# A change to a kernel

A Trainium2 kernel in raw Bass. Each change is traced through the code before it is run; then its result is given, and at the end why.

## The inputs

From the reference program:

~~~python
D_MODEL = 1024
BATCH = 1
SEQ = 1024
DEPTH = 1
DEC_BATCH = 8
DEC_SEQ = 1
PAST_LEN = 2048
PAGE_SIZE = 128
MIX_WIDTH = D_MODEL
MLA_WIDTH = D_MODEL // 2
GLA_WIDTH = MIX_WIDTH - MLA_WIDTH
MLA_HEADS = 4
MLA_V = MLA_WIDTH // MLA_HEADS
MLA_NOPE = 128
MLA_ROPE = 64
Q_RANK = (3 * D_MODEL) // 8
KV_RANK = D_MODEL // 4
MLA_SCALE = (MLA_NOPE + MLA_ROPE) ** -0.5
ROPE_THETA = 10000.0
Q_BLOCK = 128
GLA_HEADS = 4
GLA_DV = GLA_WIDTH // GLA_HEADS
GLA_DK = GLA_DV // 2
GATE_RANK = 16
GATE_TAU = 16.0
GLA_CHUNK = 64
D_FF = 4 * D_MODEL
ALPHA = (2.0 * DEPTH) ** 0.25
BETA = (8.0 * DEPTH) ** -0.25
EPS = 1e-5
IN_SIZES = (Q_RANK, KV_RANK, MLA_ROPE, GLA_HEADS * GLA_DK, GLA_HEADS * GLA_DK,
            GLA_WIDTH, GATE_RANK, GLA_WIDTH)
IN_COLS = sum(IN_SIZES)
kernel_name = 'hymba_mla_gla_deepnorm_decode_step'
_drawn_inputs = setup_inputs
def setup_inputs(seed: int = 0) -> dict:
    key = jax.random.key(seed)
    ks = jax.random.split(key, 24)
    n_pages = PAST_LEN // PAGE_SIZE
    n_used = DEC_BATCH * n_pages
    n_phys = n_used + n_used // 4
    nrm = jax.random.normal
    f32 = jnp.float32
    L = DEPTH
    page_table = jax.random.permutation(ks[5], n_phys)[:n_used].reshape(DEC_BATCH, n_pages).astype(jnp.int32)
    return {
        'x_prompt': nrm(ks[0], (BATCH, SEQ, D_MODEL), f32),
        'x_sample': nrm(ks[1], (DEC_BATCH, DEC_SEQ, D_MODEL), f32),
        'cache_ckv': nrm(ks[2], (L, n_phys, PAGE_SIZE, KV_RANK), f32),
        'cache_krope': nrm(ks[3], (L, n_phys, PAGE_SIZE, MLA_ROPE), f32),
        'state_gla': 0.5 * nrm(ks[4], (L, DEC_BATCH, GLA_HEADS, GLA_DK, GLA_DV), f32),
        'page_table': page_table,
        'w_in': nrm(ks[6], (L, D_MODEL, IN_COLS), f32) * D_MODEL ** -0.5,
        'mla_q_norm': 1.0 + 0.02 * nrm(ks[7], (L, Q_RANK), f32),
        'mla_w_uq': nrm(ks[8], (L, Q_RANK, MLA_HEADS * (MLA_NOPE + MLA_ROPE)), f32) * Q_RANK ** -0.5,
        'mla_kv_norm': 1.0 + 0.02 * nrm(ks[9], (L, KV_RANK), f32),
        'mla_w_uk': nrm(ks[10], (L, KV_RANK, MLA_HEADS, MLA_NOPE), f32) * KV_RANK ** -0.5,
        'mla_w_uv': nrm(ks[11], (L, KV_RANK, MLA_HEADS, MLA_V), f32) * (BETA * KV_RANK ** -0.5),
        'gla_w_gate2': nrm(ks[12], (L, GATE_RANK, GLA_HEADS * GLA_DK), f32) * GATE_RANK ** -0.5,
        'gla_b_gate': 0.1 * nrm(ks[13], (L, GLA_HEADS * GLA_DK), f32),
        'gla_norm': 1.0 + 0.02 * nrm(ks[14], (L, GLA_DV), f32),
        'w_out': nrm(ks[15], (L, MIX_WIDTH, D_MODEL), f32) * (BETA * MIX_WIDTH ** -0.5),
        'ln1_g': 1.0 + 0.02 * nrm(ks[16], (L, D_MODEL), f32),
        'ln1_b': 0.02 * nrm(ks[17], (L, D_MODEL), f32),
        'mlp_w1': nrm(ks[18], (L, D_MODEL, D_FF), f32) * (BETA * D_MODEL ** -0.5),
        'mlp_w2': nrm(ks[19], (L, D_FF, D_MODEL), f32) * (BETA * D_FF ** -0.5),
        'ln2_g': 1.0 + 0.02 * nrm(ks[20], (L, D_MODEL), f32),
        'ln2_b': 0.02 * nrm(ks[21], (L, D_MODEL), f32),
    }
def setup_inputs(seed=0):
    import zlib
    import numpy as np
    out = dict(_drawn_inputs(seed))
    spreads = {}
    factors = {'cache_ckv': 7.721,
     'cache_krope': 8.0,
     'mla_q_norm': 8.0,
     'mla_w_uk': 2.968,
     'gla_norm': 25.905,
     'ln1_g': 7.692,
     'ln1_b': 7.842,
     'ln2_g': 8.718,
     'ln2_b': 8.11}
    for name, (base, spread) in spreads.items():
        noise = np.random.default_rng([zlib.crc32(name.encode()), seed]).standard_normal(out[name].shape)
        drawn = base * np.exp(spread * noise) if base else spread * noise
        out[name] = __import__('jax').numpy.asarray(drawn.astype(out[name].dtype))
    for name, factor in factors.items():
        out[name] = (out[name] * factor).astype(out[name].dtype)
    return out
~~~

## The kernel

This version passes the check below. Parts that the changes do not touch are left out, as marked.

~~~python
from contextlib import ExitStack
import concourse.bass as bass
from concourse import mybir
ALU = mybir.AluOpType
ACT = mybir.ActivationFunctionType
AX = mybir.AxisListType
F32 = mybir.dt.float32
F32R = mybir.dt.float32r
U32 = mybir.dt.uint32
I32 = mybir.dt.int32
P = 128
D = 1024
TP, NB = 1024, 8
T = TP + NB
BLK = T // 3
KD = D // P
TT = TP // P + 1
QR, KVR, ROPE, NOPE = 384, 256, 64, 128
HEADS, DK, DV, GR = 4, 64, 128, 16
CH = 64
NCH = TP // CH
PAST, PAGE = 2048, 128
PAGES = PAST // PAGE
# ... lines 24 to 35 left out
ROW_CQ, ROW_CKV, ROW_KR, ROW_GQ, ROW_GK, ROW_GV, ROW_GG = 0, 3, 5, 6, 8, 10, 14
# ... lines 37 to 47 left out
CONST_W = _at
def tok(t):
    return (t * P, P) if t < TP // P else (TP, NB)
def hymba_step(nc, a, out, scratch, zs, hvs, w2s):
    with ExitStack() as ctx:
        def sem(name):
            return ctx.enter_context(nc.semaphore(name))
        def sb(at, name, shape, dt=F32):
            assert at % 8 == 0, name
            with nc.sbuf_tensor(name + "_below", [P, at], F32):
                with nc.sbuf_tensor(name, shape, dt) as t:
                    return t
# ... lines 60 to 63 left out
        PERSIST = 8 + CONST_W + 40 + NB * PAGES
        mixT = sb(PERSIST, "mixT", [P, KD, T])
        AREA = PERSIST + KD * T
# ... lines 67 to 91 left out
            def wait(self, eng, key):
                eng.wait_ge(self.full_sem, self.full0 + self.at[key] + 1)
# ... lines 94 to 114 left out
        at = AREA
        xTh = sb(at, "xTh", [P, KD, T], F32R); at += KD * T
        xTl = sb(at, "xTl", [P, KD, T], F32R); at += KD * T
        xraw = sb(PERSIST, "x_T_raw", [P, KD, T])
# ... lines 119 to 152 left out
        GLA_IN = AREA + 28352
# ... lines 154 to 161 left out
        o_all = sb(PERSIST, "o_units", [P, NU, KVR])
        qb = sb(PERSIST + NU * KVR, "q_blocks", [P, NB, 4, 3, 32])
        pex = sb(PERSIST + 7168, "p_decode", [P, 2, PG * 32])
        pet = sb(PERSIST + 7680, "p_decode_T", [P, 2, PG, 32])
# ... lines 166 to 197 left out
        def load_pages(eng, u, dst, lo, done):
# ... lines 199 to 201 left out
            for j, page in enumerate(regs):
                src = a["pages"][bass.ds(page, 1)].rearrange("o p c -> (o p) c")[:, lo:lo + dst.shape[-1]]
                eng.dma_start(dst[:, u % 2, j, :], src).then_inc(done[u % 2], 16)
# ... lines 205 to 289 left out
        def act_project(act):
# ... lines 291 to 297 left out
            for m in range(ROW_GG):
# ... lines 299 to 303 left out
                if m <= ROW_KR:
                    dst = dcq[:, m, :] if m < ROW_CKV else dck[:, m - ROW_CKV, :] if m < ROW_KR else dkr[0:ROPE, :]
                    act.activation(dst, psum[0:min(M, ROPE) if m == ROW_KR else P, 3 * (m % 2) + 2, BLK - NB:BLK], ACT.Copy).then_inc(dc_done, 1)
# ... lines 307 to 521 left out
        def dve_decode(dve, p):
# ... lines 523 to 647 left out
            if p == UV_AT:
                key = ("uv",)
                gb.wait(dve, key)
                gb.free(dve.tensor_copy(mixT[:, 0:4, TP:T], gb.of(key)[:, 0:32].rearrange("p (h b) -> p h b", h=HEADS)), key)
# ... lines 652 to 693 left out
        kz = [mixT[0:NB, 1 + 2 * r, 0:TP].rearrange("p (b c) -> p b c", b=4) for r in range(2)]
        state = [mixT[:, 2 * r, 0:TP].rearrange("p (b f v) -> p b f v", b=4, f=2) for r in range(2)]
# ... lines 696 to 722 left out
        def sp_gla_v(sp, t):
            if t == 0:
                stored(sp, ROW_GG - 1), stored(sp, ROW_GG - 2)
                sp.dma_start(gs[:], scratch[ROW_GQ:ROW_GG, :, TP:T].rearrange("m p t -> p m t")).then_inc(gs_loaded, 16)
# ... lines 727 to 1049 left out
            o = gout[:, t0:t1].rearrange("p t (h v) -> p (t h) v", h=4)
            ins = dve.tensor_tensor(o, o, grs[:, 4 * t0:4 * t1].unsqueeze(2).broadcast_to([P, 4 * (t1 - t0), DV]), ALU.mult)
            if t1 in (NORM_A, 8):
                ins.then_inc(gon_done, 1)
        def gated(dve, t):
            key = ("gT", t)
            c = slice(t * P, (t + 1) * P)
            gb.wait(dve, key)
            if t == 0:
                dve.wait_ge(silu_done, 1)
                dve.wait_ge(proj_out, NT)
            gb.free(dve.scalar_tensor_tensor(mixT[:, 4:8, c], gb.of(key).rearrange("p (h c) -> p h c", h=4), cols[:, GN:GN + 1],
                                             mixT[:, 4:8, c], ALU.mult, ALU.mult), key)
        def dve_gla(dve):
            for s in range(SLOTS, SLOTS + 3):
                dve_slot(dve, s)
            dve_rstd_rms(dve, 0)
            dve.sem_inc(rk_done, 1)
            lo_of(dve, "wr"), lo_of(dve, "cq0")
            for s in range(SLOTS + 3, SLOTS + 6):
                dve_slot(dve, s)
            lo_of(dve, "cq1"), lo_of(dve, "cq2")
            gated(dve, 2), gated(dve, 3), gated(dve, 4)
            variance(dve, 1)
            dve_ckv_scaled(dve, 0), dve_ckv_scaled(dve, 1)
            rstd_gla(dve, 1)
            normed(dve, NORM_A, 8)
            dve.tensor_tensor(os_[:], os_[:], grs[:, 32:36].unsqueeze(2).broadcast_to([P, 4, DV]), ALU.mult).then_inc(osn_done, 1)
            for t in range(NORM_A, 8):
                gated(dve, t)
            gated_sample(dve)
        def gated_sample(dve):
            key = ("gTs",)
            gb.wait(dve, key)
            for f in range(2):
                g = mixT[:, 4 + 2 * f:6 + 2 * f, TP:T]
                o = gb.of(key)[:, 2 * P * f:2 * P * (f + 1)].rearrange("p (b d) -> p d b", d=32)[:, 0:2, :]
                ins = dve.scalar_tensor_tensor(g, o, cols[:, GN:GN + 1], g, ALU.mult, ALU.mult)
            gb.free(ins, key)
        def pool_gla(pool):
            dq.wait(pool, ("val", NU - 1))
            pool.memset(qt[:], 0.0).then_inc(gz_done, 1)
            pool.memset(kh[:], 0.0).then_inc(gz_done, 1)
            pool.memset(hist[:, 0], 0.0).then_inc(gz_done, 1)
            pool.memset(am[:], 0.0).then_inc(gz_done, 1)
            stored(pool, ROW_GG - 1), stored(pool, ROW_GG - 2)
            pool.memset(qd[:], 0.0).then_inc(gz_done, 1)
            pool.wait_ge(ks_done, 1)
            gb.wait(pool, ("oM",))
            for r in range(2):
                pool.tensor_tensor(kz[r], ks[:].unsqueeze(1).broadcast_to([NB, 4, 256]), ident[0:NB, 4 * r:4 * r + 4].unsqueeze(2).broadcast_to([NB, 4, 256]),
                                   ALU.mult).then_inc(kz_done, 1)
        def newton(dve, y, v, tmp):
            dlink(dve, dve.tensor_tensor(tmp, y, y, ALU.mult))
            dlink(dve, dve.scalar_tensor_tensor(tmp, tmp, -0.5, v, ALU.mult, ALU.mult))
            dlink(dve, dve.scalar_tensor_tensor(y, tmp, 1.5, y, ALU.add, ALU.mult))
        at = AREA
        cqh, cql = (sb(at + i * 3 * TP, f"cq_{n}", [P, 3, TP], F32R) for i, n in enumerate(("hi", "lo"))); at += 6 * TP
        ckh, ckl = (sb(at + i * 2 * TP, f"ckv_{n}", [P, 2, TP], F32R) for i, n in enumerate(("hi", "lo"))); at += 4 * TP
        krh, krl = (sb(at + i * TP, f"krope_{n}", [P, TP], F32R) for i, n in enumerate(("hi", "lo"))); at += 2 * TP
        qrs = sb(at, "qrope_stacked", [P, HEADS, TP], F32R)
        qrl = [sb(PERSIST + 2 * i * T, f"qrope_lo{i}", [P, TP], F32R) for i in range(2)]
        cqsq = sb(at, "cq_squares", [P, 3, TP]); at += 4 * TP
        V_AT = at
        vh, vl = (sb(at + i * 4096, f"v_{n}", [P, 8, 512], F32R) for i, n in enumerate(("hi", "lo"))); at += 8192
        LOOP_AT = at
        pth, ptl = (sb(at + i * 4096, f"pT_{n}", [P, 8, 512], F32R) for i, n in enumerate(("hi", "lo"))); at += 8192
        prow = sb(at, "p_rows", [P, 2, TP]); at += 2 * TP
        qo = [sb(at + i * TP, f"q_odd_{n}", [P, TP], F32R) for i, n in enumerate(("hi", "lo"))]; at += 2 * TP
        knh, knl = (sb(at + i * TP, f"kn_{n}", [P, TP], F32R) for i, n in enumerate(("hi", "lo"))); at += 2 * TP
# ... lines 1120 to 1125 stand in the diff
        stat = sb(at, "softmax_stats", [P, 4, 8]); at += 32
        rvar, rstdc, rtmp = (sb(at + 16 * i, n, [P, 2, 8]) for i, n in enumerate(("rms_var", "rms_rstd", "rms_tmp"))); at += 48
        rqs, nrqs = (sb(at + 8 * i, n, [P, 8]) for i, n in enumerate(("q_scale", "q_scale_negative"))); at += 16
        assert at <= 53200
        cqraw = sb(V_AT + 128, "cq_raw", [P, 3, TP])
        krd, krs = (sb(V_AT + 128 + n * TP, name, [P, TP]) for n, name in ((4, "krope_twice"), (5, "krope_swapped")))
        assert V_AT + 128 + 6 * TP <= STAGE_AT
        at = STAGE_AT + 2 * T
        assert V_AT + 8 * TP <= at
        ckraw = sb(at + T, "ckv_raw", [P, 2, TP]); at += T + 2 * TP
        wrraw = sb(at, "wqrope_raw", [P, 2, 3, P]); at += 768
        wrh, wrl = (sb(at + i * 768, f"wqrope_{n}", [P, 2, 3, P], F32R) for i, n in enumerate(("hi", "lo"))); at += 1536
        assert at <= GLA_IN + 16 * P
        xr = sb(GLA_IN + 16 * P, "q_rope_in", [P, 2, TP])
        ntmp = sb(GLA_IN + 16 * P + 2 * TP, "rope_tmp", [P, TP])
        cksq = [mixT[:, 1 + 2 * r, 0:TP] for r in range(2)]
        rope = [mixT[:, 1 + 2 * r, 0:TP] for r in range(2)]
        M_TASKS = [("bc", 0), ("bc", 1)]
        for pr in range(2):
            M_TASKS += [("qr", pr, 0), ("qr", pr, 1)] + [("nq",)] * pr + [("qs", pr, 0), ("qs", pr, 1)]
        M_TASKS += [("v", t) for t in range(8)]
        mb = Banks("mla_setup_bank", list(range(6)), M_TASKS)
        cq_loaded, ck_loaded = sem("mla_cq_loaded"), sem("mla_ckv_loaded")
        kr_loaded, KR_BASE, rope_loaded, ROPE_BASE, wr_loaded, WR_BASE = gr_loaded, 48, s_const, 32, duq_loaded, 32
        cksq_done, cqsq_done, cqsum_done, rv_done, rr_done, rk_done, rq_done = (sem("mla_" + n) for n in (
            "ckv_squares", "cq_squares", "cq_squares_summed", "rms_var", "rms_root", "rstd_k", "rstd_q"))
        mh_done, ml_done, cks_done, rows_stored, dnew_stored = (sem("mla_" + n) for n in ("hi", "lo", "ckv_scaled", "latent_stored", "new_latent_stored"))
        qs_stacked, QS_BASE = dnew_stored, 32
        kr_done, qx_done, qrope_done = sem("krope_done"), sem("qrope_in"), sem("qrope_done")
        C2 = [slice(b * 512, b * 512 + 512) for b in range(2)]
        SPLITS = ["wr", "cq0", "cq1", "cq2", "ck0", "ck1", "uv", "q0", "kr", "q1"] + [f"v{t}" for t in range(8)]
        def split_parts(name):
            if name == "wr":
                return wrh[:], wrl[:], wrraw[:], None
            if name == "uv":
                return wuvh[:], wuvl[:], uvd[:], None
            if name[:2] == "ck":
                k = int(name[2])
                return ckh[:, k], ckl[:, k], ckraw[:, k], None
            if name[:2] == "cq":
                k = int(name[2])
                return cqh[:, k], cql[:, k], cqraw[:, k], cols[:, QN + k:QN + k + 1]
            if name == "kr":
                return krh[:], krl[:], krd[:], None
            if name[0] == "q":
                i = int(name[1])
                return qrs[:, 2 * i], qrl[i][:], xr[:, i], None
            t = int(name[1])
            return vh[:, t], vl[:, t], mb.of(("v", t)), None
        def hi_of(act, name):
            h, _, s, g = split_parts(name)
            if name in ("q0", "q1"):
                i, hh = int(name[1]), half(1)
                act.activation(qrs[hh, 2 * i + 1], xr[hh, i], ACT.Copy)
            if g is None:
                act.activation(h, s, ACT.Copy).then_inc(mh_done, 1)
            else:
                act.activation(h, s, ACT.Copy, scale=g).then_inc(mh_done, 1)
        def lo_of(dve, name):
            h, l, s, g = split_parts(name)
            dve.wait_ge(mh_done, SPLITS.index(name) + 1)
            if g is None:
                ins = dve.tensor_tensor(l, s, h.bitcast(F32), ALU.subtract)
            else:
                ins = dve.scalar_tensor_tensor(l, s, g, h.bitcast(F32), ALU.mult, ALU.subtract)
            if name[0] == "v":
                mb.free(ins, ("v", int(name[1])))
            else:
                ins.then_inc(ml_done, 1)
        def split(eng, name):
            eng.wait_ge(ml_done, SPLITS.index(name) + 1)
        def passes(pe, o, pairs, stop=True, start=True):
            n = 3 * len(pairs)
            for i, (w, x) in enumerate((w, x) for (wh, wl), (xh, xl) in pairs for w, x in ((wh, xh), (wh, xl), (wl, xh))):
                mm = pe.matmul(o, w, x, start=(start and i == 0), stop=(stop and i == n - 1))
            return mm
# ... lines 1202 to 1205 left out
        def sp_ckv_in(sp):
            gb.read(sp, ("uv",))
            sp.wait_ge(dnew_stored, 32)
            sp.dma_start(ckraw[:], scratch[ROW_CKV:ROW_CKV + 2, :, 0:TP].rearrange("m p t -> p m t")).then_inc(ck_loaded, 16)
        def sp_heads_in(sp):
            sp.wait_ge(winl_done, NT)
            sp.wait_ge(proj_mm, NT - 1)
            sp.dma_start(cqraw[:], scratch[ROW_CQ:ROW_CQ + 3, :, 0:TP].rearrange("m p t -> p m t")).then_inc(cq_loaded, 16)
            for i in range(2):
                sp.dma_start(krd[ROPE * i:ROPE * i + ROPE, :], scratch[ROW_KR, 0:ROPE, 0:TP]).then_inc(kr_loaded, 16)
# ... lines 1216 to 1224 left out
            for i in range(2):
                sp.dma_start(rope[i], r[:, i, 0:TP]).then_inc(rope_loaded, 16)
        def sp_mla_in(sp):
            sp.wait_ge(proj_mm, NT)
            for i in range(2):
                for j in range(2):
                    sp.dma_start(krs[ROPE * i + 32 * j:ROPE * i + 32 * j + 32, :],
                                 scratch[ROW_KR, 32 * (1 - j):32 * (1 - j) + 32, 0:TP]).then_inc(kr_loaded, 16)
# ... lines 1233 to 1237 left out
            for i in range(2):
                if i:
                    sp.wait_ge(qs_stacked, QS_BASE + 32)
                split(sp, f"q{i}")
                sp.dma_start(qrs[half(0), 2 * i + 1].bitcast(F32), qrl[i][half(1), :].bitcast(F32)).then_inc(qs_stacked, 16)
                sp.dma_start(qrs[half(1), 2 * i].bitcast(F32), qrl[i][half(0), :].bitcast(F32)).then_inc(qs_stacked, 16)
# ... lines 1244 to 1255 left out
        def pe_rope_in(pe, pr):
            for b in range(2):
                mb.begin(pe, ("qr", pr, b))
                mb.full(passes(pe, mb.of(("qr", pr, b)), [((wrh[:, pr, k], wrl[:, pr, k]), (cqh[:, k, C2[b]], cql[:, k, C2[b]])) for k in range(3)]))
        def pe_rope_swap(pe, pr):
            for b in range(2):
                mb.begin(pe, ("qs", pr, b))
                pe.wait_ge(qx_done, 2 * pr + b + 1)
                mb.full(pe.matmul(mb.of(("qs", pr, b)), const("swap"), xr[:, pr, C2[b]], start=True, stop=True))
        def pe_mla_in(pe):
            pe.wait_ge(proj_out, NT)
            pe.wait_ge(rk_done, 1)
            for b in range(2):
                mb.begin(pe, ("bc", b))
                for j in range(4):
                    t = 4 * b + j
                    mm = pe.matmul(mb.of(("bc", b))[:, j * P:(j + 1) * P], rstdc[:, 0, t:t + 1].broadcast_to([P, P]), ident, start=True, stop=True)
                mb.full(mm)
            split(pe, "cq2")
            pe_rope_in(pe, 0)
            for t in range(NORM_A, 8):
                pe_gla_task(pe, ("gT", t))
            pe_gla_task(pe, ("gTs",))
            pe_rope_swap(pe, 0)
            pe_rope_in(pe, 1)
            mb.begin(pe, ("nq",))
            pe.wait_ge(cqsum_done, 2)
            mb.full(pe_norm_sums(pe, mb.of(("nq",)), cqsq[:, 0]))
            pe_rope_swap(pe, 1)
            gb.read(pe, ("gT", 7)), gb.read(pe, ("gTs",))
            split(pe, "ck1")
            pe_qk(pe, -1)
            split(pe, "uv")
            for t in range(8):
                mb.begin(pe, ("v", t))
                c = slice(t * P, (t + 1) * P)
                mb.full(passes(pe, mb.of(("v", t)), [((ckh[:, k, c], ckl[:, k, c]), (wuvh[:, k], wuvl[:, k])) for k in range(2)]))
        def act_root_rms(act, i):
            act.wait_ge(rv_done, i + 1)
            act.activation(rstdc[:, i, :], rvar[:, i, :], ACT.Abs_reciprocal_sqrt).then_inc(rr_done, 1)
        def act_mla_in(act):
            for k in range(2):
                act.wait_ge(cks_done, k + 1)
                hi_of(act, f"ck{k}")
            for k in range(3):
                act.activation(cqsq[:, k], cqraw[:, k], ACT.Square).then_inc(cqsq_done, 1)
            for b in range(2):
                rope_evacuate(act, 0, b)
            head_hi(act, 0)
            gb.wait(act, ("gT", 7))
            hi_of(act, "uv")
            for b in range(2):
                rope_evacuate(act, 1, b)
            act.wait_ge(qrope_done, 1)
            mb.wait(act, ("nq",))
            hi_of(act, "q0")
            act_root_rms(act, 1)
            act.wait_ge(gst_stored, 80)
            act_head_part(act, ("q", 0, 0))
            act_head_part(act, ("q", 0, 1))
            act.wait_ge(kr_done, 1)
            hi_of(act, "kr")
            act_head_part(act, ("k", 0, 0))
            act_head_part(act, ("k", 0, 1))
            act.wait_ge(qrope_done, 2)
            hi_of(act, "q1")
            act.wait_ge(rows_stored, 32)
            for t in range(8):
                mb.wait(act, ("v", t))
                hi_of(act, f"v{t}")
        def rope_evacuate(act, pr, b):
            mb.wait(act, ("qr", pr, b))
            mb.free(act.activation(xr[:, pr, C2[b]], mb.of(("qr", pr, b)), ACT.Copy), ("qr", pr, b))
            mb.read(act, ("qr", pr, b))
            act.sem_inc(qx_done, 1)
# ... lines 1331 to 1337 stand in the diff
            dve.tensor_tensor(wql[:], wqraw[:], wqh[:].bitcast(F32), ALU.subtract).then_inc(wh_lo, 1)
        def dve_var_rms(dve, i, bank, key, n):
            bank.wait(dve, key)
            bank.free(dve.tensor_scalar(rvar[:, i, :], bank.of(key)[:, 0:8], 1.0 / n, EPS, ALU.mult, ALU.add), key)
            bank.read(dve, key)
            dve.sem_inc(rv_done, 1)
        def dve_rstd_rms(dve, i):
            dve.wait_ge(rr_done, i + 1)
            newton(dve, rstdc[:, i], rvar[:, i], rtmp[:, i])
            newton(dve, rstdc[:, i], rvar[:, i], rtmp[:, i])
        def dve_ckv_scaled(dve, k):
            for b in range(2):
                mb.wait(dve, ("bc", b))
                ins = dve.scalar_tensor_tensor(ckraw[:, k, C2[b]], ckraw[:, k, C2[b]], cols[:, KVN + k:KVN + k + 1], mb.of(("bc", b)), ALU.mult, ALU.mult)
                if k == 1:
                    mb.free(ins, ("bc", b))
            if k == 0:
                ins.then_inc(cks_done, 1)
            else:
                mb.read(dve, ("bc", 1))
                dve.sem_inc(cks_done, 1)
        def dve_rope(dve, pr):
            for b in range(2):
                o, c = xr[:, pr, C2[b]], C2[b]
                mb.wait(dve, ("qs", pr, b))
                dve.tensor_tensor(o, o, rope[0][:, c], ALU.mult)
                mb.free(dve.tensor_tensor(ntmp[:, c], mb.of(("qs", pr, b)), rope[1][:, c], ALU.mult), ("qs", pr, b))
                mb.read(dve, ("qs", pr, b))
                ins = dve.tensor_tensor(o, o, ntmp[:, c], ALU.add)
            ins.then_inc(qrope_done, 1)
        def dve_krope(dve):
            dve.wait_ge(kr_loaded, KR_BASE + 96)
            dve.wait_ge(rope_loaded, ROPE_BASE + 32)
            dve.tensor_tensor(krd[:], krd[:], rope[0], ALU.mult)
            dlink(dve, dve.tensor_tensor(krs[:], krs[:], rope[1], ALU.mult))
            dve.tensor_tensor(krd[:], krd[:], krs[:], ALU.add).then_inc(kr_done, 1)
        def dve_mla_in(dve):
            dve.wait_ge(cqsq_done, 3)
            for k in (1, 2):
                ins = dve.tensor_tensor(cqsq[:, 0], cqsq[:, 0], cqsq[:, k], ALU.add)
                ins.then_inc(cqsum_done, 1)
                dve.wait_ge(cqsum_done, k)
            dve.wait_ge(rope_loaded, ROPE_BASE + 32)
            dve_rope(dve, 0)
            head_lo(dve, 0)
            lo_of(dve, "ck0"), lo_of(dve, "ck1")
            dve_var_rms(dve, 1, mb, ("nq",), 3 * P)
            lo_of(dve, "uv")
            dve_krope(dve)
            dve.wait_ge(gst_stored, 80)
            dve_head_part(dve, ("q", 0, 0))
            dve_head_part(dve, ("q", 0, 1))
            dve_rope(dve, 1)
            dve_head_part(dve, ("k", 0, 0))
            dve_head_part(dve, ("k", 0, 1))
            lo_of(dve, "q0")
            lo_of(dve, "kr")
            dve_rstd_rms(dve, 1)
            dve.tensor_scalar(rqs[:], rstdc[:, 1, :], SCALE, None, ALU.mult)
            dve.tensor_scalar(nrqs[:], rstdc[:, 1, :], -SCALE, None, ALU.mult).then_inc(rq_done, 1)
            dve.wait_ge(rq_done, 1)
            lo_of(dve, "q1")
            for t in range(8):
                lo_of(dve, f"v{t}")
        UNITS = 8 * HEADS
        def qk_tasks(v):
            if v == -1:
                return [("q", 0, b) for b in range(2)] + [("k", 0, b) for b in range(2)]
# ... lines 1406 to 1412 stand in the diff
                W_TASKS += qk_tasks(-1)
            if v >= 3 and (v - 3) % 4 == 3:
                W_TASKS += [("pv", (v - 3) // 8, (v - 3) % 8 // 4)]
            W_TASKS += qk_tasks(v)
        wk = Banks("head_bank", [6, 7], W_TASKS)
        tp = Banks("pT_bank", [4, 5], [(u, g) for u in range(UNITS) for g in range(1 + (u % 8 >= 4))])
        sc_full, nb_done, ex_done, pn_done, wk_hi, tp_hi = (sem(n) for n in (
            "scores_full", "softmax_bias", "softmax_exp", "p_normed", "head_hi_part", "pT_hi_part"))
        HI = [k for k in W_TASKS if k[0] != "pv"]
        def sc_view(u):
            i = u % 8
            w = max((i + 1) * P, 256)
            nb = 1 if w <= 512 else 2
            return psum[:, 2 * (u % 2):2 * (u % 2) + nb, 0:w // nb], nb, w // nb
        def sc_used(u):
            s, nb, w = sc_view(u)
            return s[:, :, 0:P] if u % 8 == 0 else s
        def blocks(u, g):
            return range(4 * g, min(4 * g + 4, u % 8 + 1))
        def pe_qk(pe, v):
            for kind, h, b in qk_tasks(v):
                key = (kind, h, b)
                pe.wait_ge(wh_lo, h + 1)
                wk.begin(pe, key)
                if kind == "q":
                    wk.full(passes(pe, wk.of(key), [((wqh[:, k], wql[:, k]), (cqh[:, k, C2[b]], cql[:, k, C2[b]])) for k in range(3)]))
                else:
# ... lines 1440 to 1451 stand in the diff
                act_head_part(act, key)
        def dve_qk(dve, v):
            for key in qk_tasks(v):
                dve_head_part(dve, key)
        def pe_mla(pe):
            def scores(v):
                h, i = v // 8, v % 8
                if i == 0:
                    wk.read(pe, ("k", h, 1))
                    wk.read(pe, ("k", h, 0))
                    wk.read(pe, ("q", h, 1)), wk.read(pe, ("q", h, 0))
                    if h == 0:
                        split(pe, "kr")
                        mb.read(pe, ("v", 7)), mb.read(pe, ("v", 6))
                    if h < 2:
                        pe.wait_ge(qs_stacked, QS_BASE + 32 * (h + 1))
                if v >= 2:
                    pe.wait_ge(ex_done, v - 1)
                s, nb, w = sc_view(v)
# ... lines 1471 to 1477 stand in the diff
            def values(u):
                h, hf = u // 8, u % 8 // 4
                key = ("pv", h, hf)
                tp.read(pe, (u, len(range(1 + (u % 8 >= 4))) - 1))
                if hf:
                    tp.read(pe, (u, 0))
                wk.begin(pe, key)
                for j in range(4 * hf + 4):
                    q0 = max(0, j - 4 * hf) * P
                    for n, (vv, pp) in enumerate(((vh, pth), (vh, ptl), (vl, pth))):
                        mm = pe.matmul(wk.of(key)[:, q0:512], vv[:, j, HEAD[h] * P:(HEAD[h] + 1) * P], pp[:, j, q0:512],
                                       start=(j == 0 and n == 0), stop=(j == 4 * hf + 3 and n == 2))
                wk.full(mm)
            def idle_end(n):
                key = ("pv", HEADS - 1, 1)
                wk.begin(pe, key)
                for _ in range(n):
                    pe.matmul(wk.of(key), knh[:, 0:P], knh[:, 0:512], start=True, stop=True)
            def probabilities_T(u):
                pe.wait_ge(pn_done, u + 1)
                for g in range(1 + (u % 8 >= 4)):
                    tp.begin(pe, (u, g))
                    for j in blocks(u, g):
# ... lines 1501 to 1508 stand in the diff
                if 0 <= v - 2 < UNITS:
# ... lines 1510 to 1517 stand in the diff
            return t[:, b[0]:b[-1] + 1, (u % 4) * P:(u % 4 + 1) * P]
        def tp_cols(u, g):
            return tp.of((u, g))[:, 0:len(blocks(u, g)) * P].rearrange("p (j c) -> p j c", c=P)
        def act_mla(act):
            def probabilities_hi(u):
                for g in range(1 + (u % 8 >= 4)):
                    tp.wait(act, (u, g))
                    act.activation(pt_cols(pth, u, g), tp_cols(u, g), ACT.Copy).then_inc(tp_hi, 1)
            for v in range(UNITS + 2):
                exp_first = v % 4 == 2
                if v >= 2 and not exp_first:
                    probabilities_hi(v - 2)
                if v < UNITS:
                    act.wait_ge(nb_done, v + 1)
                    if v >= 2 and exp_first:
                        tp.wait(act, (v - 2, 1 if (v - 2) % 8 >= 4 else 0))
                    s = sc_used(v)
                    act.activation(prow[:, v % 2, 0:(v % 8 + 1) * P].rearrange("p (n w) -> p n w", n=s.shape[1]), s, ACT.Exp,
                                   scale=rqs[:, v % 8:v % 8 + 1], bias=stat[:, v % 4, 1:2], accum_out=stat[:, v % 4, 2:3]).then_inc(ex_done, 1)
                if exp_first:
                    if v >= 6:
# ... lines 1539 to 1546 stand in the diff
            for v in range(UNITS + 3):
                if v < UNITS:
                    s, nb, w = sc_view(v)
                    i = v % 8
                    dve.wait_ge(sc_full, v + 1)
                    diag = s[:, 0, 0:P] if i == 0 else s[:, nb - 1, w - P:w]
                    dlink(dve, dve.tensor_tensor(diag, diag, const("causal"), ALU.add))
                    dlink(dve, dve.tensor_reduce(stat[:, v % 4, 0:1], sc_used(v), AX.XY, ALU.max))
                    dve.tensor_scalar(stat[:, v % 4, 1:2], stat[:, v % 4, 0:1], nrqs[:, i:i + 1], None, ALU.mult).then_inc(nb_done, 1)
                u = v - 1
                if 0 <= u < UNITS:
                    dve.wait_ge(ex_done, u + 1)
# ... lines 1559 to 1566 stand in the diff
                    wk.free(dve.tensor_copy(mixT[:, HEAD[h], hf * 512:hf * 512 + 512], wk.of(key)), key)
                u = v - 2
                if 0 <= u < UNITS:
                    for g in range(1 + (u % 8 >= 4)):
# ... lines 1571 to 1585 stand in the diff
        NBK = 4
        BW, TH = T // 4, T // 2
        C4 = [slice(b * BW, (b + 1) * BW) for b in range(NBK)]
        XHALF = [slice(0, 4), slice(4, 8)]
        woraw = sb(AREA, "wout_raw", [P, WO_SLOTS, D])
        wohl = sb(AREA + WO_SLOTS * D, "wout_split", [P, KD, 2, D], F32R)
        wojunk = sb(AREA + WO_SLOTS * D, "wout_sum_out", [P, KD, 2, D])
        assert WO_SLOTS * D + len(WO_EARLY) * 2 * D <= 10 * TP
        MIX_AT = AREA + WO_SLOTS * D + KD * 2 * D
        mixs = [[sb(MIX_AT + s * 2 * KD * BW + i * KD * BW, f"mix_{s}_{n}", [P, KD, BW], F32R) for i, n in enumerate(("hi", "lo"))]
                for s in range(2)]
        zT = sb(PERSIST, "z_T", [P, KD, T])
        ln_at = 8 + CONST_COLS["swap"][0]
        xmean = sb(ln_at, "x_mean", [P, BW])
        qsum = sb(ln_at + BW + 6, "ln_square_sum", [P, BW])
        rstd = sb(ln_at + 2 * BW + 12, "ln_rstd", [P, BW])
        wosum = sb(ln_at + T, "wout_row_means", [P, KD])
        assert T + KD <= CONST_COLS["sel4"][0] - CONST_COLS["swap"][0]
        RING_AT = AREA + 28880
        sq1 = sb(RING_AT + 4096, "z_squares", [P, KD, BW])
        XV_AT = dict(t2=4112, t3=8240, t1=12368, t4=16496, b22=20624, b11=35208, b21=39336)
        xvh, xvl = ({v: sb(AREA + at_v + i * 4 * TH, f"x_{v}_{n}", [P, 4, TH], F32R) for v, at_v in XV_AT.items()}
                    for i, n in enumerate(("hi", "lo")))
        w1in = [sb(AREA + i * 2048, f"w1_raw{i}", [P, 4, 512]) for i in range(2)]
        w1early = [sb(AREA + XV_AT["t4"] + i * 1024, f"w1_raw_early{i}", [P, 2, 512]) for i in range(2)]
        u1h = sb(AREA + 24752, "first_products", [P, 4, 2, TH])
        u23 = sb(ln_at, "product_sums", [P, 2, TH])
        w1vh, w1vl = (sb(RING_AT + i * 512, f"w1_variant_{n}", [P, 4608], F32R) for i, n in enumerate(("hi", "lo")))
        ws0, ws1 = (sb(RING_AT + 5120 + i * 512, f"w1_sums{i}", [P, 512]) for i in range(2))
        assert RING_AT + 6144 <= AREA + XV_AT["b11"]
        assert MIX_AT + 4 * KD * BW <= RING_AT
        xr_loaded, XR_BASE = [cq_loaded, ck_loaded, gs_loaded, x_loaded[2]], [16] * 4
        wo_loaded = win_loaded + x_loaded[0:2]
        WO_BASE = [16 * (NT // 2)] * 2 + [16] * 2
        y_stored = sem("y_stored")
        wo_hi, wo_lo, mx_hi, mx_lo, wo_mm, z_done = (sem(n) for n in (
            "wout_hi_done", "wout_lo_done", "mix_hi_done", "mix_lo_done", "wout_multiplied", "z_done"))
        xm_loaded, xc_done, lnsq_done, qsum_done, var_mm, v_done, r_done, t_done = (sem("ln1_" + n) for n in (
            "x_means_loaded", "x_centred", "squared", "squares_summed", "var_multiplied", "var_done", "rsqrt_done", "scaled"))
        aff_done, xv_hi, xv_lo, xt_done = (sem(n) for n in ("x1_affine", "x_variant_hi", "x_variant_lo", "x_variant_summed"))
        zs_stored, zb_loaded, w1early_loaded, ONE_IN = x_loaded[3], x_loaded[4], x_loaded[5], 16
        st_loaded, PAGES_IN = kp_loaded, 16 * PG * NU // 2
        hvb_stored, HVB_IN, hva_done, HVA_IN = (duv_loaded, gst_loaded), (16 * 1, 16 * 4), gr_ones, 1
        hv_stored, GLA_ROWS_IN = gv_loaded, 16 * 4
        w2_loaded, W2L_IN = (gqk_loaded[0], xm_stored), (16 * 4, 16)
        w2s_stored, W2S_IN = (gqk_loaded[1], pt_loaded), (16 * 4, 16)
        VAR_BANK = psum[:, 7, 0:BW]
        BOTH_1 = [("b11", 0), ("b21", 0), ("b11", 1), ("b21", 1)]
        XV_HI = {v: i + 1 for i, v in enumerate(BOTH_1 + [("b22", 0), ("t1", 0), ("t3", 0), ("t2", 0), ("t1", 1),
                                                         ("t2", 1), ("b22", 1), ("t3", 1), ("t4", 0), ("t4", 1)])}
        XV_LO = {v: i + 1 for i, v in enumerate(BOTH_1 + [("b22", 0), ("t1", 0), ("t2", 0), ("t1", 1), ("t2", 1),
                                                         ("t3", 0), ("t3", 1), ("t4", 0), ("t4", 1), ("b22", 1)])}
        XT = {v: i + 1 for i, v in enumerate([("t1", 0), ("t3", 0), ("t2", 0), ("t1", 1), ("t2", 1), ("t3", 1), ("t4", 0), ("t4", 1)])}
        def xv_cols(s):
            return slice(s * BW, (s + 1) * BW)
        def xv_source(v, s):
            h = 1 if v in ("b21", "b22", "t4") else 0
            return zT[:, XHALF[h], C4[2 + s if v in ("b22", "t3") else s]]
        def mix_ready(b):
            return KD + b if b else KD
        def load_wo(sp, i):
            k = K_ORDER[i]
            sp.dma_start(woraw[:, i % WO_SLOTS, :], a["w_out"][0, k * P:(k + 1) * P, :]).then_inc(wo_loaded[i % WO_SLOTS], 16)
        def load_w1(sp, n):
            sp.dma_start(w1in[n % 2][:], a["w1"][n]).then_inc(st_loaded[n % 2], 16)
        def sp_out(sp):
            for i in range(WO_SLOTS, KD):
                sp.wait_ge(wo_lo, i - WO_SLOTS + 1)
                load_wo(sp, i)
            xT = a["x_T"].rearrange("(k p) t -> p k t", p=P)
            def load_residual(b):
# ... lines 1657 to 1701 left out
        def pe_out(pe):
            for k in range(KD):
                pe.wait_ge(mx_lo, k + 1)
                pe.wait_ge(wo_lo, k + 1)
                for m in range(7):
                    if k == 0 and m == 6:
                        wk.read(pe, ("pv", HEADS - 1, 1)), wk.read(pe, ("pv", HEADS - 1, 0))
# ... lines 1709 to 1730 left out
        def act_out(act):
            def mix_hi(b):
                act.activation(mixs[b % 2][0][:], mixT[:, :, C4[b]], ACT.Copy).then_inc(mx_hi, 1)
            wk.wait(act, ("pv", HEADS - 1, 1))
            mh = mixs[0][0]
            for i, k in enumerate(K_ORDER):
                if i == 4:
                    wk.read(act, ("pv", HEADS - 1, 1)), wk.read(act, ("pv", HEADS - 1, 0))
# ... lines 1739 to 1823 left out
        def dve_out(dve):
            wk.read(dve, ("pv", HEADS - 1, 1)), wk.read(dve, ("pv", HEADS - 1, 0))
# ... lines 1826 to 1975 left out
        hv = sb(PERSIST, "hid_variants", [P, 14, TH])
        w2low = sb(PERSIST + 7224, "w2_left_half", [P, 2, 512])
        w2up = sb(AREA + 25272, "w2_right_half", [P, 2, 512])
        w2three = sb(AREA + 26304, "w2_odd_three", [P, 3, 512])
        w2fourth = sb(AREA + 28368, "w2_odd_fourth", [P, 512])
# ... lines 1981 to 2331 left out
        VR_AT = [AREA + 35208, AREA + 4112, AREA + 12368]
        vhh, vhl, vwh, vwl = ([sb(at_r + off, f"step_{n}{i}", [P, w], F32R) for i, at_r in enumerate(VR_AT)]
                              for n, off, w in (("hid_hi", 0, 4 * TH), ("hid_lo", 4 * TH, 4 * TH), ("w2_hi", 8 * TH, 2048), ("w2_lo", 8 * TH + 2048, 2048)))
        STAGE = [AREA, PERSIST + 4 * T + 8]
        stw = [sb(at_s, f"step_w2_raw{i}", [P, 2048]) for i, at_s in enumerate(STAGE)]
        sth = [sb(at_s + 2048, f"step_hid_raw{i}", [P, 4 * TH]) for i, at_s in enumerate(STAGE)]
        FIRST = [PERSIST + 4 * T, AREA, AREA + 2056]
        stw0 = [sb(at_s, f"step_w2_first{i}", [P, 1024]) for i, at_s in enumerate(FIRST)]
        sth0 = [sb(at_s + 1024, f"step_hid_first{i}", [P, 2 * TH]) for i, at_s in enumerate(FIRST)]
        assert STAGE[1] + 4112 <= PERSIST + KD * T and 4 * T + 1024 + T <= 7224
# ... lines 2342 to 2348 left out
        acc = sb(AREA + 20624, "y_sums", [P, 28, TH])
# ... lines 2350 to 2487 left out
        wmean = sb(PERSIST + 4 * T, "w2_row_means", [P, 8])
        w2c = sb(STAGE[0], "last_w2_raw", [P, 2, 2, 2, 512])
        wcjunk = sb(STAGE[1], "last_w2_sum_out", [P, NC, 2, 512])
        hch, hcl = (sb(VR_AT[0] + i * NC * T, f"last_hid_{n}", [P, NC, T], F32R) for i, n in enumerate(("hi", "lo")))
        wch, wcl = (sb(VR_AT[2] + i * NC * D, f"last_w2_{n}", [P, 2, 2, 2, 512], F32R) for i, n in enumerate(("hi", "lo")))
        squares = sb(VR_AT[1], "y_squares", [P, KD, T])
        YSTAT_AT = AREA + 20624 + 24 * TH
# ... lines 2495 to 2720 left out
def _tables():
# ... lines 2722 to 2742 left out
    pos = np.concatenate([np.arange(TP), np.full(NB, PAST)]).astype(np.float32)
# ... lines 2744 to 2747 left out
_OUTS = dict(
    y_T=(D, T), ckv_T=(KVR, TP), krope_T=(ROPE, TP), gla_prompt=(1, 1, HEADS, DK, DV),
    ckv_sT=(KVR, NB), krope_sT=(ROPE, NB), gla_sample=(1, NB, HEADS, DK, DV))
def kernel(x_prompt, x_sample, cache_ckv, cache_krope, state_gla, page_table, w_in, mla_q_norm, mla_w_uq,
# ... lines 2752 to 2763 left out
    cols[:, 38], cols[:, 39] = rope[:, TP], rope[:, T + TP]
# ... lines 2765 to 2800 left out
    return (np.ascontiguousarray(y[None, :TP]), np.ascontiguousarray(y[TP:, None]), ckv, krope, got["gla_prompt"],
            ckv_s, krope_s, got["gla_sample"])
~~~

## The check

Each version is built for the chip and then run in the instruction-level simulator with its race detector on. The run must end, and the outputs must be finite and agree with the reference within bounds. A version can fail by a data race, a semaphore race, a deadlock, NaN or inf, wrong values, a read of memory that it has not written, or a refusal by the build. The simulator fills memory that was never written with NaN and refuses most reads of bytes that still belong to an earlier tile.

## Change 1, to the kernel above

~~~diff
--- before.py
+++ after.py
@@ -1120,6 +1120,10 @@
         wuvh, wuvl = (sb(at + i * 1024, f"wuv_{n}", [P, 2, 512], F32R) for i, n in enumerate(("hi", "lo")))
         qe = [sb(at + i * TP, f"q_even_{n}", [P, TP], F32R) for i, n in enumerate(("hi", "lo"))]; at += 2 * TP
         qh, ql = (qo[0], qe[0]), (qo[1], qe[1])
+        kn1h, kn3h = (sb(PERSIST + 2 * i * T, n, [P, TP], F32R) for i, n in enumerate(("kn_second_hi", "kn_last_hi")))
+        kn1l = sb(PERSIST + 2 * T, "kn_second_lo", [P, TP], F32R)
+        kn3l = sb(AREA + 3 * TP, "kn_last_lo", [P, TP], F32R)
+        kn_hi, kn_lo = (knh, kn1h, knh, kn3h), (knl, kn1l, knl, kn3l)
         at = GLA_IN + PAGE_RING + T + 256 + TT * 256
         wqh, wql = (sb(at + i * 640, f"whead_{n}", [P, 5, P], F32R) for i, n in enumerate(("hi", "lo"))); at += 1280
         wqraw = sb(at, "whead_raw", [P, 5, P]); at += 640
@@ -1331,7 +1335,7 @@
         def head_hi(act, h):
             act.wait_ge(wh_loaded, 32 * (h + 1))
             if h >= 1:
-                wk.wait(act, ("k", h - 1, 1))
+                wk.wait(act, ("k", h - 1, 1)), wk.wait(act, ("q", h - 1, 1))
             act.activation(wqh[:], wqraw[:], ACT.Copy).then_inc(wh_hi, 1)
         def head_lo(dve, h):
             dve.wait_ge(wh_hi, h + 1)
@@ -1406,7 +1410,9 @@
             h, i = v // 8 + 1, v % 8
             if h >= HEADS:
                 return []
-            return [("q", h, i // 2 - 1)] if i in (2, 4) else [("k", h, b) for b in range(2)] if i == 7 else []
+            i -= 2 if h == 1 else 0
+            return [(("k", "q")[i // 2], h, i % 2)] if 0 <= i < 4 else []
+        HEAD_AT = {1: 1, 6: 2, 13: 3}
         W_TASKS = []
         for v in range(UNITS + 3):
             if v == 0:
@@ -1440,12 +1446,16 @@
                     wk.full(passes(pe, wk.of(key), [((wqh[:, 3 + k], wql[:, 3 + k]), (ckh[:, k, C2[b]], ckl[:, k, C2[b]])) for k in range(2)]))
         def act_head_part(act, key):
             wk.wait(act, key)
-            dst = qh[key[1] % 2] if key[0] == "q" else knh
+            dst = qh[key[1] % 2] if key[0] == "q" else kn_hi[key[1]]
+            if key == ("k", 1, 0):
+                act.wait_ge(qs_stacked, QS_BASE + 64)
             act.activation(dst[:, C2[key[2]]], wk.of(key), ACT.Copy).then_inc(wk_hi, 1)
         def dve_head_part(dve, key):
             h, c = key[1], C2[key[2]]
             dve.wait_ge(wk_hi, HI.index(key) + 1)
-            hi, lo = (qh[h % 2], ql[h % 2]) if key[0] == "q" else (knh, knl)
+            hi, lo = (qh[h % 2], ql[h % 2]) if key[0] == "q" else (kn_hi[h], kn_lo[h])
+            if key == ("k", 1, 0):
+                dve.wait_ge(qs_stacked, QS_BASE + 64)
             wk.free(dve.tensor_tensor(lo[:, c], wk.of(key), hi[:, c].bitcast(F32), ALU.subtract), key)
         def act_qk(act, v):
             for key in qk_tasks(v):
@@ -1471,7 +1481,7 @@
                 qc = slice(i * P, (i + 1) * P)
                 for p in range(nb):
                     kc = slice(p * w, (p + 1) * w)
-                    passes(pe, s[:, p, :], [((qh[h % 2][:, qc], ql[h % 2][:, qc]), (knh[:, kc], knl[:, kc]))], stop=False)
+                    passes(pe, s[:, p, :], [((qh[h % 2][:, qc], ql[h % 2][:, qc]), (kn_hi[h][:, kc], kn_lo[h][:, kc]))], stop=False)
                     pe.matmul(s[:, p, :], qrs[:, HEAD[h], qc], krh[:, kc], start=False, stop=False)
                     mm = pe.matmul(s[:, p, :], qrs[:, HEAD[h], qc], krl[:, kc], start=False, stop=True)
                 mm.then_inc(sc_full, 1)
@@ -1501,8 +1511,7 @@
                         mm = pe.transpose(tp.of((u, g))[:, (j % 4) * P:(j % 4 + 1) * P], prow[:, u % 2, j * P:(j + 1) * P], ident)
                     tp.full(mm)
             for v in range(UNITS + 3):
-                late = v % 8 == 0 and 0 < v < UNITS
-                if v < UNITS and not late:
+                if v < UNITS:
                     scores(v)
                 if v >= UNITS:
                     idle_end((10, 2, 4)[v - UNITS])
@@ -1510,8 +1519,6 @@
                     probabilities_T(v - 2)
                 if v >= 3 and (v - 3) % 4 == 3:
                     values(v - 3)
-                if late:
-                    scores(v)
                 pe_qk(pe, v)
         def pt_cols(t, u, g):
             b = blocks(u, g)
@@ -1539,8 +1546,8 @@
                         wk.wait(act, ("pv", (v - 3) // 8, (v - 3) % 8 // 4))
                     probabilities_hi(v - 2)
                 act_qk(act, v)
-                if v % 8 == 1 and v // 8 + 1 < HEADS:
-                    head_hi(act, v // 8 + 1)
+                if v in HEAD_AT:
+                    head_hi(act, HEAD_AT[v])
                 if v in WO_EARLY:
                     wout_hi(act, WO_EARLY.index(v))
         def dve_mla(dve):
@@ -1559,8 +1566,8 @@
                     dlink(dve, dve.reciprocal(stat[:, u % 4, 3:4], stat[:, u % 4, 2:3]))
                     c = slice(0, (u % 8 + 1) * P)
                     dve.tensor_scalar(prow[:, u % 2, c], prow[:, u % 2, c], stat[:, u % 4, 3:4], None, ALU.mult).then_inc(pn_done, 1)
-                u = v - 3
-                if u >= 0 and u % 4 == 3:
+                u = v - 3 if v != 32 else 27
+                if u >= 0 and u % 4 == 3 and v != 30:
                     h, hf = u // 8, u % 8 // 4
                     key = ("pv", h, hf)
                     wk.wait(dve, key)
@@ -1571,15 +1578,17 @@
                         dve.wait_ge(tp_hi, tp.at[(u, g)] + 1)
                         tp.free(dve.tensor_tensor(pt_cols(ptl, u, g), tp_cols(u, g), pt_cols(pth, u, g).bitcast(F32), ALU.subtract), (u, g))
                 dve_qk(dve, v)
-                if v % 8 == 1 and v // 8 + 1 < HEADS:
-                    head_lo(dve, v // 8 + 1)
+                if v in HEAD_AT:
+                    head_lo(dve, HEAD_AT[v])
                 if v in WO_EARLY:
                     wout_lo(dve, WO_EARLY.index(v))
         def sp_mla(sp):
             for h in range(1, HEADS):
                 load_head(sp, h)
-            wk.wait(sp, ("k", HEADS - 1, 1))
+            wk.wait(sp, ("k", HEADS - 1, 1)), wk.wait(sp, ("q", HEADS - 1, 1))
             for i in range(WO_SLOTS):
+                if i == 3:
+                    sp.wait_ge(sc_full, UNITS)
                 load_wo(sp, i)
         WO_SLOTS, WO_EARLY = 4, (26, 28, 30)
         K_ORDER = [4, 5, 6, 7, *HEAD]
~~~

### Trace

1. The diff, hunk by hunk.
- a. New tensors `kn1h` at PERSIST, `kn3h` at PERSIST+2T, `kn1l` at PERSIST+2T, `kn3l` at AREA+3·TP, each [128,1024] F32R; tuples `kn_hi`, `kn_lo`.
- b. `head_hi` also waits for ("q",h-1,1) to be full.
- c. `qk_tasks` has a new schedule, which reorders `W_TASKS`, `HI` and banks 6/7; `HEAD_AT = {1:1, 6:2, 13:3}`.
- d. `act_head_part` and `dve_head_part` write `kn_hi[h]` and `kn_lo[h]`; both wait on `qs_stacked` ≥ 96 at ("k",1,0).
- e. `scores` reads `kn_hi[h]`, `kn_lo[h]`.
- f. `late` is removed, so `scores` comes first at every v.
- g. `head_hi` and `head_lo` are called at `HEAD_AT`.
- h. The DVE copy of ("pv",3,0) moves from v=30 to v=32.
- i. `sp_mla` waits for ("q",3,1) and, before `load_wo(3)`, for `sc_full` ≥ 32.

2. Schedule. With h = v//8+1, and i lowered by 2 for h=1:
- v=2,3: k(1,0), k(1,1); v=4,5: q(1,0), q(1,1).
- v=8..11: k(2,0), k(2,1), q(2,0), q(2,1).
- v=16..19: the same for head 3.
- `values` runs at v=6,10,14,…,34; pv(h,hf) at v = 8h+4hf+6.

3. Addresses, in words per partition, T=1032. `mixT` row r starts at PERSIST+r·T.
- `kn1h` = row 0 = `qrl[0]`.
- `kn1l` = `kn3h` = row 2 = `qrl[1]`.
- `rope` is rows 1 and 3.
- Columns 1024–1031 of each row hold the sample outputs (`mixT[:, 0:4, TP:T]`). The new tensors are 1024 wide and leave them alone.
- `kn3l` at AREA+3072..4096 is `cql[:,0]`, since `cqh` fills 0..3072.
- `woraw` slot 3 is AREA+3·1024..4·1024, the same bytes again.

No space is added; all four names alias existing bytes.

4. Do the outputs collide with the aliases? DVE writes `mixT[:, HEAD[h], hf*512:…]`. The line defining `HEAD` is left out. The printed code constrains it: PE waits `QS_BASE + 32*(h+1)` for h<2 only, and stack i fills `qrs[:, 2i]` and `qrs[:, 2i+1]`. Hence HEAD[0] is 0 or 1, and HEAD[1] may be 2 or 3.
- Row 0 is in use as `kn1h` from v=2 to scores(15).
- Row 2 is in use as `kn1l` over the same span, then as `kn3h` from v=16 to scores(31).
- pv(0,·) lands at v=6 and 10, pv(1,·) at v=14 and 18, pv(2,·) at v=22 and 26, pv(3,·) at v=32 and 34.
- Only head 3 can take row 2, so HEAD[3]=2 is required, which agrees with hunk h. HEAD[0] and HEAD[1] must be 1 and 3, which satisfies the `qs_stacked` constraint, and HEAD[2]=0.

The value [1,3,0,2] fits every printed constraint. It is not printed, so this check stays open.

5. `kn1h` and `kn1l` over `qrl`. Who read those rows last? The four SP DMAs from `qrl[i]`, each `then_inc(qs_stacked, 16)`, which take the semaphore from 32 to 96. ACT and DVE both wait ≥ 96 before the first write. That is the full count, which by the Trainium skill, "DMA: Bandwidth & Descriptors", means all the data has landed. The earlier writers `lo_of("q0")` and `lo_of("q1")` each precede the two DMAs that read their row through `split`. The new waits close it, and the value 96 can be met only by all four increments.

6. `knh`/`knl` rewritten for head 2 at v=8,9. The last readers are scores(0..7). ACT waits `wk.wait(key)`, raised by the PE matmuls of `pe_qk(8)`, issued after scores(8). The Trainium skill, "PSUM — Partial Sum Buffer", states that matmuls start and complete in program order. DVE follows through `wk_hi`. The same chain covers `kn3h` over `kn1l`: `pe_qk(16)` comes after scores(15). DVE's earlier write of `kn1l` precedes `wk.read(("k",1,·))` in scores(8).
- `qh[h%2]`: q(2,·) at v=10,11 overwrites head 0's, last read at v=7.
- q(3,·) at v=18,19 overwrites head 1's, last read at v=15.
- q(1,·) at v=4,5 now overwrites `wuvh`/`wuvl`, whose PE reads are the earlier "v" tasks.

All of these are ordered by the full wait.

7. `kn3l` over `cql[:,0]`. This is the suspicion: is `cql[:,0]` dead when `kn3l` is first written?
- The readers of `cql` in the loop are the q tasks: `passes(pe, wk.of(key), [((wqh[:, k], wql[:, k]), (cqh[:, k, C2[b]], cql[:, k, C2[b]])) for k in range(3)])`, and k=0 is included.
- The writer is `lo[:, c]` with `kn_lo[3]`: k(3,0) at v=16 writes columns 0–511, and k(3,1) at v=17 writes columns 512–1023.
- Step 2 places q(3,0) at v=18 and q(3,1) at v=19, after those writes. They read `cql[:,0,0:512]` and `cql[:,0,512:1024]`.

So `cql[:,0]` is not dead. The key low parts overwrite it before head 3's query projection reads it. Under the old order (q at i=2,4, k at i=7) the alias would have been free, but hunk c puts k first.

8. A check on step 3's address, since the finding rests on it. `cqh, cql = (sb(at + i * 3 * TP, …` with `at = AREA` gives `cql` from AREA+3072 to AREA+6144. `kn3l = sb(AREA + 3 * TP, …, [P, TP])` covers AREA+3072 to AREA+4096. The overlap is exactly plane 0, and `ckh` starts only at 6·TP.

9. Is the read ordered after the write? `W_TASKS` around this point is pv(1,1) only at v=22, so the run is k(3,0), k(3,1), pv(1,1−1)… corrected by step 2: pv(1,0) is at v=14 and pv(1,1) at v=18, placed before `qk_tasks(18)`. The sequence is k(3,0), k(3,1), pv(1,1), q(3,0), q(3,1), alternating over two banks if `Banks` deals them in turn.
- `wk.begin(pv(1,1))` needs k(3,0) freed, which DVE's `kn3l` write of columns 0–511 does.
- `wk.begin(q(3,0))` needs k(3,1) freed, which the write of columns 512–1023 does.

The body of `begin` is left out, but with two banks both writes complete before q(3,0) starts. The read is therefore ordered and no race arises. PE reads, under the name `cq_lo`, bytes last written under `kn_last_lo`.

10. Which failure follows? The bytes are finite. If the read goes through, the term wh·xl uses the key residue in place of the query residue. Both are low parts, so the error is of residue size and may stay within bounds. The simulator's stated rule refuses most reads of bytes that still belong to an earlier tile. Here the bytes were taken over by another tensor's write and are read under the old name, which is a read of another tile's data. Whether the rule fires for raw aliased tensors is not shown by the printed lines.

11. Remaining places.
- `head_hi(2)` at v=6 waits for q(1,1), full at v=5; `head_hi(3)` at v=13 waits for q(2,1), full at v=11. The body of `load_head` is left out. PE's `wh_lo` ≥ 3 at v=8 is met by DVE's v=6, which needs only earlier PE work.
- Hunk h: v=30 is skipped, v=32 gives u=27 and v=34 gives u=31. DVE at v=31 waited `sc_full` ≥ 32, so `kn3h` is dead. pv(3,1) uses the other bank, and `idle_end` at v=32 needs only q(3,1) freed.
- `load_wo` slots 0–2 cover `cqh` and follow q(3,1). Slot 3 follows scores(31). `WO_EARLY` uses i=0..2 only, so no cycle forms.

12. Weighing. No deadlock or unordered pair was found. One fault is certain on every schedule: q(3,0) at v=18 reads `cql[:,0]` after `kn3l` has overwritten it. It is forecast to be refused as a read of another tile's bytes. If it is not refused, the outcome is either a small numeric error past the bound, since sharp softmax scores amplify it, or a pass. `HEAD` is unseen and ranks below.

Verdict before the run: it reads memory that it has not written, or goes out of bounds (chance of passing: 22 in 100).

### Result

The version read memory that it had not written, or went out of bounds.

~~~text
RuntimeError: Attempt to read data for sbuf tensor cq_lo (id: 155) accessed memory that's potentially conflicting with
  - kn_last_lo (line 58, 
~~~

## Trying a fix

Step 7 found this fault: the message's `cq_lo` is `cql`, read by ("q",3,b), and `kn_last_lo` is `kn3l`, written by ("k",3,b) beforehand. The message is cut after "line 58". Head 3's queries must precede its keys; heads 1 and 2 never write `kn3l`.

~~~diff
--- before.py
+++ after.py
@@ -1412,5 +1412,5 @@
                 return []
             i -= 2 if h == 1 else 0
-            return [(("k", "q")[i // 2], h, i % 2)] if 0 <= i < 4 else []
+            return [(("qk" if h == HEADS - 1 else "kq")[i // 2], h, i % 2)] if 0 <= i < 4 else []
         HEAD_AT = {1: 1, 6: 2, 13: 3}
         W_TASKS = []
~~~

Head 3's queries run at v=16 and 17, before its keys at 18 and 19, so the full wait for ("k",3,0) follows the last read of `cql`. Head 1's queries in `qh[1]` were last read in scores(15), so they may be replaced at v=16. Task counts and the bank positions of all tasks but head 3's queries and keys stay the same, and no space is added. The unseen `HEAD` and `Banks` bodies, or a fault hidden later, remain the risk. Chance of passing: 83 in 100.

The patched version passed the check.

The run confirms that the patched version passes the check; it was not run on a chip. The patch cures the fault: `cql` is read for the last time before `kn3l` is written, and the alias stays. It gives up head 3's keys at v=16 and 17. Bank positions rest on `Banks`, whose body is left out. In `sp_mla` the wait for `("q", HEADS - 1, 1)` is now redundant.

## Why change 1 failed

The rule is the simulator's: it refuses most reads, under one tensor's name, of bytes that were written last under the name of another tensor on the same bytes. Order between the two accesses does not help when the write comes first.

Before the change two things protected these lines. Every head's keys had their low part in `knl`, which lies outside `cql`, and the queries of heads 1 to 3 came at i=2 and 4, ahead of their keys at i=7.

A chip would be harmed too: the code multiplies `wqh[:, 0]` by key residues instead of `cq_lo`. The size of that error was not measured.

The trace in hindsight. The forecast was right, by the real cause. Steps 7 and 8 decided it, and both hold. Step 9's slip "pv(1,1) only at v=22" is false: 8·1+4·1+6 gives v=18, corrected within the step. Step 11 is false in "`idle_end` at v=32 needs only q(3,1) freed": `W_TASKS` ends q(3,1), pv(2,0), pv(2,1), pv(3,0), pv(3,1), so with the two banks dealt in turn, as step 9 takes them, the task to be freed before pv(3,1) is pv(2,1), which DVE frees at v=26. Step 4 inferred `HEAD`, whose defining line is left out; steps 9 and 11 rested on the unprinted `begin` and `load_head`. The message settles step 10's doubt: the rule fires for raw aliased tensors. The patched version keeps the row aliases, so step 4's collision doubt is closed in the simulator. No second fault showed.

To carry over. When a change places a new buffer on an existing tensor's bytes, or reorders tasks that use such shared bytes, list every reader of the old tensor under the new order. Confirm that each one is ordered before the new buffer's first write, or that it follows a fresh write of the old tensor which is itself ordered after the new buffer's last read.
